# A change to a kernel

A Trainium2 kernel in raw Bass. Each change is traced through the code before it is run; then its result is given, and at the end why.

## The inputs

From the reference program:

~~~python
D_MODEL = 1024
BATCH = 1
SEQ = 512
DEPTH = 2
DEC_BATCH = 1
DEC_SEQ = 32
PAST_LEN = 128
CHUNK = 64
BAND_CHUNKS = 8
HEAD_DIM = 64
A_HEADS = 8
B_HEADS = 8
B_KEY_DIM = 64
B_VAL_DIM = 64
D_A = A_HEADS * HEAD_DIM
D_B = B_HEADS * B_KEY_DIM
AB_IN = 3 * D_A + 4 * D_B
REL_CLIP = 128
HGRN_BLOCK = 16
CONV_WIDTH = 3
N_GROUPS = 4
EXPERTS_PER_GROUP = 8
N_EXPERTS = N_GROUPS * EXPERTS_PER_GROUP
TOP_K_IN_GROUP = 2
D_EXPERT = 256
N_AB = (DEPTH + 1) // 2
N_C = DEPTH // 2
RMS_EPS = 1e-6
NEG_INF = -1e30
kernel_name = "chunk_band_hgrn2_shortconv_hmoe_step"
_drawn_inputs = setup_inputs
def setup_inputs(seed: int = 0) -> dict:
    key = jax.random.key(seed)
    ks = jax.random.split(key, 32)
    f32 = jnp.float32
    nrm = lambda k, shape, scale: jax.random.normal(k, shape, f32) * scale
    L_A = min(BAND_CHUNKS * CHUNK, PAST_LEN)
    return {
        "x_prompt": nrm(ks[0], (BATCH, SEQ, D_MODEL), 1.0),
        "x_sample": nrm(ks[1], (DEC_BATCH, DEC_SEQ, D_MODEL), 1.0),
        "cache_a_k": nrm(ks[2], (N_AB, DEC_BATCH, L_A, A_HEADS, HEAD_DIM), 1.0),
        "cache_a_v": nrm(ks[3], (N_AB, DEC_BATCH, L_A, A_HEADS, HEAD_DIM), 1.0),
        "state_hgrn": nrm(ks[4], (N_AB, DEC_BATCH, B_HEADS, B_KEY_DIM, B_VAL_DIM), 0.3),
        "state_conv": nrm(ks[5], (N_C, DEC_BATCH, CONV_WIDTH - 1, D_MODEL), 0.5),
        "norm_mix": 1.0 + nrm(ks[6], (DEPTH, D_MODEL), 0.01),
        "norm_ffn": 1.0 + nrm(ks[7], (DEPTH, D_MODEL), 0.01),
        "w_in_ab": nrm(ks[8], (N_AB, D_MODEL, AB_IN), D_MODEL ** -0.5),
        "w_out_ab": nrm(ks[9], (N_AB, D_A + D_B, D_MODEL), (D_A + D_B) ** -0.5),
        "q_norm": 1.0 + nrm(ks[10], (N_AB, HEAD_DIM), 0.01),
        "k_norm": 1.0 + nrm(ks[11], (N_AB, HEAD_DIM), 0.01),
        "rel_bias": nrm(ks[12], (N_AB, A_HEADS, 2 * REL_CLIP + 1), 0.1),
        "hgrn_lb_logits": nrm(ks[13], (N_AB + 1, D_B), 0.5),
        "hgrn_out_norm": 1.0 + nrm(ks[14], (N_AB, D_B), 0.01),
        "w_in_c": nrm(ks[15], (N_C, D_MODEL, 3 * D_MODEL), D_MODEL ** -0.5),
        "conv_w": nrm(ks[16], (N_C, CONV_WIDTH, D_MODEL), CONV_WIDTH ** -0.5),
        "w_out_c": nrm(ks[17], (N_C, D_MODEL, D_MODEL), D_MODEL ** -0.5),
        "w_group": nrm(ks[18], (DEPTH, D_MODEL, N_GROUPS), D_MODEL ** -0.5),
        "b_group": nrm(ks[19], (DEPTH, N_GROUPS), 0.01),
        "w_expert": nrm(ks[20], (DEPTH, D_MODEL, N_EXPERTS), D_MODEL ** -0.5),
        "b_expert": nrm(ks[21], (DEPTH, N_EXPERTS), 0.01),
        "w1": nrm(ks[22], (DEPTH, N_EXPERTS, D_MODEL, D_EXPERT), D_MODEL ** -0.5),
        "w3": nrm(ks[23], (DEPTH, N_EXPERTS, D_MODEL, D_EXPERT), D_MODEL ** -0.5),
        "w2": nrm(ks[24], (DEPTH, N_EXPERTS, D_EXPERT, D_MODEL), D_EXPERT ** -0.5),
    }
def setup_inputs(seed=0):
    import zlib
    import numpy as np
    out = dict(_drawn_inputs(seed))
    spreads = {}
    factors = {}
    for name, (base, spread) in spreads.items():
        noise = np.random.default_rng([zlib.crc32(name.encode()), seed]).standard_normal(out[name].shape)
        drawn = base * np.exp(spread * noise) if base else spread * noise
        out[name] = __import__('jax').numpy.asarray(drawn.astype(out[name].dtype))
    for name, factor in factors.items():
        out[name] = (out[name] * factor).astype(out[name].dtype)
    return out
~~~

## The kernel

This version passes the check below. Parts that the changes do not touch are left out, as marked.

~~~python
from contextlib import ExitStack
import numpy as np
import concourse.bass as bass
from concourse import mybir
F32 = mybir.dt.float32
F32R = mybir.dt.float32r
BF16 = mybir.dt.bfloat16
I32 = mybir.dt.int32
U32 = mybir.dt.uint32
ALU = mybir.AluOpType
ACT = mybir.ActivationFunctionType
AX = mybir.AxisListType
P = 128
D = 1024
KT = D // P
SEQ, DEC, PAST = 512, 32, 128
T = SEQ + DEC
NC = 5
ROWS = [128, 128, 128, 128, 32]
HALF = T // 2
NH, HD = 8, 64
DA = NH * HD
# ... lines 23 to 25 left out
PAIR = 2 * BLK
NPR = T // PAIR
EPS = 1e-6
NG, EPG = 4, 8
# ... lines 30 to 33 left out
NR = NG + NE
CONV_BANKS = [6, 4, 0, 6, 4]
GROUPS = [4, 3, 5, 6, 0, 1, 2]
HG = DA // 2
UNITS = [NC, NC, 4, 4, 4, 4, 4, 4, NC, NC, NC, NC, NC, NC]
UNIT_END = [sum(UNITS[:n + 1]) for n in range(14)]
FIRST = [end - units for end, units in zip(UNIT_END, UNITS)]
SHARED = range(FIRST[6], FIRST[11])
UNIT_BANK = [u % 2 if u in SHARED else u % 4 for u in range(UNIT_END[-1])]
MASKED = -1e30
DROP = 35
LOW = 32
SLOTS = [[2, 3, 0, 1, 4, 5], [0, 1, 2, 3, 4, 5]]
OQ = 4
OW = D // OQ
def hmoe_step(nc, x_prompt, x_sample, cache_a_k, cache_a_v, state_hgrn, state_conv, norm_mix, norm_ffn,
# ... lines 50 to 55 left out
    def at(name, kb, shape, dt=F32):
        return nc.alloc_sbuf_tensor_at(name, shape, dt, offset=BASE + int(kb * KB))
    def sem(name):
        return ctx.enter_context(nc.semaphore(name))
    with ctx:
# ... lines 61 to 68 left out
        def small(name, n, dt=F32):
            nonlocal sm
            t = at(name, sm, [P, n], dt)
            sm += -(-n * 4 // 32) * 32 / KB
            return t
        frame_no = small("frame_no", NC)
        frame_ok = small("frame_ok", NC)
        rev4 = small("rev4", NG)
        rev8 = small("rev8", EPG)
        epsc = small("epsc", 1)
# ... lines 79 to 91 stand in the diff
        hrs = small("hrs", 2 * NH)
        rsum = small("rsum", NC * NH)
        rinv = small("rinv", 2 * NH)
        nmaxs = small("nmaxs", NC * NH)
# ... lines 96 to 107 left out
        gmix = at("gmix", 28, [P, D])
        gffn = at("gffn", 32, [P, D])
        RING = 36
        w13 = [at(f"w13_{s}", RING + 24 * s, [P, 2, KT, DE]) for s in range(6)]
# ... lines 112 to 118 stand in the diff
        wab_hi = [at(f"wab_hi{s}", RING + 16 * s + 8, [P, KT, HG], F32R) for s in range(3)]
        xc_hi = at("xc_hi", 152, [P, KT, T], F32R)
        xp_lo = at("xp_lo", MISC + 20, [P, KT, T], F32R)
# ... lines 122 to 128 stand in the diff
        cumT = at("cumT", HI + 28.5, [P, 4, T])
        qdecT = at("qdecT", HI + 37, [P, 4, T])
        fT = at("fT", 132, [P, 4, T])
        gateT = at("gateT", 140.5, [P, 4, T])
        kcT = at("kcT", RING + 29, [P, 4, P])
        va = at("va", MISC, [P, NC, DA])
# ... lines 135 to 141 stand in the diff
        tmpS = at("tmpS", 30, [P, 4, HD])
        am = [at(f"am{i}", HI + 28.5 + i, [P, 2, 4, PAIR]) for i in range(NC)]
        kr = [at(f"kr{i}", MISC + 2 * i, [P, DA]) for i in range(NC)]
        ot = at("ot", HI + 45.5, [P, DA])
# ... lines 146 to 148 left out
        prT = [at(f"prT{i}", RING + 2 * i, [P, 4, P]) for i in range(2)]
        dg = at("dg", RING + 4, [P, 2, 4, P])
        rb = at("rb", RING + 8, [P, 4, P])
        zA = at("zA", RING + 10, [P, 4, P])
# ... lines 153 to 159 stand in the diff
        wo_hi = [[at(f"wo_hi{l}_{q}", OUT_W[l][q][1], [P, KT, OW], F32R) for q in range(OQ)] for l in range(2)]
        zA_hi = at("zA_hi", 188.5, [P, 4, T], F32R)
        zB_hi = at("zB_hi", 140.5, [P, 4, T], F32R)
        zB_lo = at("zB_lo", 132, [P, 4, T], F32R)
        zA_lo = at("zA_lo", 197, [P, 4, T], F32R)
        wr = at("wr", MISC + 36.5, [P, KT, NR])
# ... lines 166 to 208 left out
        bank = [banks[:, i, :] for i in range(8)]
        revs_dram = nc.dram_tensor("rev_bias_copies", [NH, 32, 640], F32, kind="Internal").ap()
        x_dram = [nc.dram_tensor(f"x_rows{i}", [T, D], F32, kind="Internal").ap() for i in range(2)]
        y_dram = [nc.dram_tensor(f"y_rows{i}", [2 * T * 2, 512], F32, kind="Internal").ap() for i in range(2)]
        tab_mm = sem("tab_mm"); rev_ok = sem("rev_ok")
# ... lines 214 to 220 stand in the diff
        w_hi = sem("w_hi"); w_lo = sem("w_lo")
        z_hi = sem("z_hi"); z_lo = sem("z_lo")
        z_mm = sem("z_mm"); z_free = [sem(f"z_free{b}") for b in range(4)]
        f_ok = sem("f_ok"); ln_ok = sem("ln_ok"); cum_ok = sem("cum_ok"); exp_ok = sem("exp_ok")
        hg_ok = sem("hg_ok")
        qsq_ok = sem("qsq_ok"); qms_ok = sem("qms_ok"); qrt_ok = sem("qrt_ok"); qk_ok = sem("qk_ok")
        v_ok = sem("v_ok"); out_dma = sem("out_dma"); sh_out = sem("sh_out"); qkT_mm = sem("qkT_mm"); qkT_ok = sem("qkT_ok")
        rb_dma = sem("rb_dma"); bias_in = sem("bias_in");
        cache_in = sem("cache_in"); kc_mm = sem("kc_mm"); kc_ok = sem("kc_ok"); st_in = sem("st_in")
        ko_mm = sem("ko_mm"); ko_ok = sem("ko_ok"); a_mm = sem("a_mm"); a_ok = sem("a_ok")
        u_mm = sem("u_mm"); st_ok = sem("st_ok"); o_mm = sem("o_mm"); osq_ok = sem("osq_ok"); hms_ok = sem("hms_ok")
        zt_ok = sem("zt_ok"); zt_mm = sem("zt_mm"); orms_ok = sem("orms_ok"); zB_ok = sem("zB_ok")
        s_mm = sem("s_mm"); s_ok = sem("s_ok"); p_ok = sem("p_ok"); pT_mm = sem("pT_mm")
        pT_a = sem("pT_a"); pT_d = sem("pT_d"); pv_mm = sem("pv_mm"); dg_ok = sem("dg_ok"); rb_mm = sem("rb_mm"); rb_ok = sem("rb_ok"); zn_ok = sem("zn_ok")
        zAh_ok = sem("zAh_ok"); zA_ok = sem("zA_ok")
# ... lines 236 to 252 left out
        NXT = 2 * NC
# ... lines 254 to 262 left out
        def freed(unit, b):
            return len([u for u in range(unit + 1) if UNIT_BANK[u] == b])
# ... lines 265 to 271 left out
        def bc(ap, shape):
            return ap.to_broadcast(shape)
        zeroed = []
        @block.sync
        def _(sp):
            def x_load(c):
                src = x_prompt[0, c * P:(c + 1) * P, :] if c < 4 else x_sample[0, :, :]
                sp.dma_start(H[0:ROWS[c], c, :], src).then_inc(rows_in[c], 16)
            def group_load(n, parts=1):
                first = GROUPS[n // 2] * DA + (n % 2) * HG
                kt = KT // parts
                for i in range(parts):
                    sp.dma_start(wab[n % 3][:, i * kt:(i + 1) * kt, :],
                                 w_in_ab[0, i * kt * P:(i + 1) * kt * P, first:first + HG].rearrange("(k p) n -> p k n", p=P)).then_inc(wab_in[n % 3], 16)
            x_load(0)
            sp.dma_start(gmix[:], norm_mix[0:1, :].partition_broadcast(P)).then_inc(gmix_in, 16)
            group_load(0, 2)
            for c in range(1, NC):
                x_load(c)
# ... lines 291 to 300 stand in the diff
            sp.dma_start(revs_dram[:, :, 0:639], bc(rev[:, 0:639].unsqueeze(1), [NH, 32, 639])).then_inc(rb_dma, 16)
            for n in range(3, 14):
                sp.wait_ge(z_mm, UNIT_END[n - 3])
# ... lines 304 to 311 left out
            sp.dma_start(nk_s[0, 0, 0:PAST - DEC], cache_a_k[0, 0, DEC:]).then_inc(out_dma, 16)
            sp.dma_start(nv_s[0, 0, 0:PAST - DEC], cache_a_v[0, 0, DEC:]).then_inc(out_dma, 16)
            sp.wait_ge(qk_ok, 4 * NC)
# ... lines 315 to 328 stand in the diff
            out_load(0, 0)
            sp.dma_start(kc[:], cache_a_k[0, 0].rearrange("t h d -> t (h d)")).then_inc(cache_in, 16)
            sp.dma_start(vc[:], cache_a_v[0, 0].rearrange("t h d -> t (h d)")).then_inc(cache_in, 16)
            def w13_load(l, e, s, done):
                for part, w in enumerate((w1, w3)):
                    sp.dma_start(w13[s][:, part, :, :], w[l, bass.ds(e, 1)].rearrange("e (p k) f -> p (e k) f", p=P)).then_inc(done, 16)
            def w2_load(l, e, s, done):
                sp.dma_start(w2s[s][:], w2[l, bass.ds(e, 1)].rearrange("e (a p) n -> p (e a) n", p=P)).then_inc(done, 16)
# ... lines 337 to 342 left out
            def first_load(l, j):
                for part in range(2):
                    expert_load(l, j, part)
            def router_load(l):
                sp.dma_start(wr[:, :, 0:NG], w_group[l].rearrange("(p k) n -> p k n", p=P)).then_inc(wr_in, 16)
                sp.dma_start(wr[:, :, NG:NR], w_expert[l].rearrange("(p k) n -> p k n", p=P)).then_inc(wr_in, 16)
                sp.dma_start(biasr[:, 0:NG], b_group[l:l + 1, :].partition_broadcast(P)).then_inc(wr_in, 16)
                sp.dma_start(biasr[:, NG:NR], b_expert[l:l + 1, :].partition_broadcast(P)).then_inc(wr_in, 16)
# ... lines 351 to 354 left out
            def mixture(l):
                for c in range(NC):
                    sp.wait_ge(xn_ok, NC * (2 * l + 1) + c + 1)
# ... lines 358 to 364 stand in the diff
                for e in range(6, NE):
                    sp.wait_ge(h_mm, l * NE + e - 5)
# ... lines 367 to 369 left out
                if l == 0:
                    sp.wait_ge(g_mm, 2 * PAIRS)
                    sp.dma_start(gmix[:], norm_mix[1:2, :].partition_broadcast(P)).then_inc(gmix_in, 16)
                    sp.wait_ge(w2_in[SLOTS[0][(NE - 1) % 6]], 16 * fetched(0, NE - 1))
# ... lines 374 to 394 left out
            sp.wait_ge(s_ok, NC * NH)
# ... lines 396 to 401 left out
            first_load(0, 0)
            out_load(0, 3)
            sp.wait_ge(op_mm, NC)
# ... lines 405 to 412 stand in the diff
            sp.wait_ge(lg_mm, 2)
            router_load(1)
# ... lines 415 to 429 left out
            sp.wait_ge(op_mm, OQ * NC + NC)
            out_load(1, 2)
            sp.wait_ge(op_mm, OQ * NC + 2 * NC)
            with nc.allow_non_contiguous_dma(reason="two frames of each feature"):
                for j, dst in enumerate((nconv_p, nconv_s)):
# ... lines 435 to 442 stand in the diff
                dst = y_prompt[0, c * P:(c + 1) * P, :] if c < 4 else y_sample[0, :, :]
                sp.dma_start(dst, H[0:ROWS[c], c, :]).then_inc(out_dma, 16)
            sp.wait_ge(out_dma, 16 * (10 + NC))
        @block.gpsimd
        def _(pool):
# ... lines 448 to 482 left out
            def split(raw, hi, lo):
# ... lines 484 to 487 left out
                for r, x, y in zip(raw, hi, lo):
                    last = pool.tensor_tensor(y, r, x.bitcast(F32), ALU.subtract)
                last.then_inc(w_lo, 1)
# ... lines 491 to 497 stand in the diff
            split([wo[0][0][:]], [wo_hi[0][0][:]], [wo_lo[0][0][:]])
            for l in range(2):
                def fetch(i, index, done):
                    pool.indirect_dma_start(xr[i][:, :], None, x_dram[l][:, :], bass.IndirectOffsetOnAxis(ap=index.bitcast(U32), axis=0),
                                            bounds_check=T - 1, oob_is_err=False).then_inc(done, 16)
                def scatter(i, index, done):
                    pool.indirect_dma_start(y_dram[l][:, :], bass.IndirectOffsetOnAxis(ap=index.bitcast(U32), axis=0),
                                            ys[i][:, :], None, bounds_check=4 * T - 1, oob_is_err=False).then_inc(done, 16)
# ... lines 506 to 536 left out
        def _(pe):
            def idle_products(b, count):
# ... lines 539 to 547 stand in the diff
                if n == 2:
                    low = CONV_BANKS[c]
                if n == 0 and c > 1:
                    pe.wait_ge(xt_d, NC * n + c - 1)
                if n == 2 and c > 2:
                    pe.wait_ge(xt_d, NC * n + c - 2)
                for half in range(2):
                    if n % 2 == 1 and c > 1:
                        pe.wait_ge(xt_a if half == 0 else xt_d, NC * n + c - 1)
                    for kk in range(4):
                        k = 4 * half + kk
                        last = pe.transpose(bank[low + half][:, kk * P:kk * P + ROWS[c]], (XN, XF)[n % 2][0:ROWS[c], c, k * P:(k + 1) * P],
                                            ident[0:ROWS[c], 0:ROWS[c]])
                    last.then_inc(xt_mm, 1)
            def norm_transposes(n):
                for c in range(NC):
                    norm_transpose(n, c)
            def unit(n, a):
# ... lines 566 to 589 left out
                if u_ == 0:
                    pe.wait_ge(w_lo, 1)
                    for k in range(KT):
                        last = term(wl, xc_hi, k, start=False, stop=k == KT - 1)
                last.then_inc(z_mm, 1)
            norm_transpose(0, 0)
            norm_transpose(0, 1)
            for c in range(NC):
                pe.wait_ge(xt_a, c + 1)
                pe.wait_ge(xt_d, c + 1)
# ... lines 600 to 607 stand in the diff
                    norm_transpose(0, c + 2)
            def rows_T(i):
                kind, c = divmod(i, NC)
                src = (q_tok, k_tok)[kind]
                pe.wait_ge(qk_ok, 2 * NC * kind + NC + c + 1)
                if i >= 2:
                    pe.wait_ge(qkT_ok, i - 1)
# ... lines 615 to 642 left out
            def hgrn_updates(c):
# ... lines 644 to 650 left out
                for m in range(4):
                    for r in range(ROWS[c] // PAIR):
                        rows = slice(PAIR * r, PAIR * r + PAIR)
# ... lines 654 to 658 left out
            def hgrn_out(c):
# ... lines 660 to 666 left out
                for m in range(4):
                    out = [bank[6 + par][:, m * HD:(m + 1) * HD] for par in range(2)]
                    for r in range(n // PAIR):
                        rows = slice(PAIR * r, PAIR * r + PAIR)
# ... lines 671 to 680 left out
            def hgrn_T(c):
                n = ROWS[c]
                pe.wait_ge(zt_ok, c + 1)
                pe.wait_ge(st_ok, min(c + 2, NC))
                for m in range(4):
                    last = pe.transpose(bank[2][:, m * P:m * P + n], ot[0:n, m * P:(m + 1) * P], ident[0:n, 0:n])
                last.then_inc(zt_mm, 1)
            for n in range(1, 14):
                pe.wait_ge(w_lo, n + 1)
                for a in range(UNITS[n]):
                    unit(n, a)
                    beside = FIRST[n] + a - SHARED.start
                    if 1 <= beside <= NC:
                        hgrn_keys(beside - 1)
                        hgrn_products(beside - 1)
                    if beside == 6:
# ... lines 697 to 707 stand in the diff
            def cached_T():
                pe.wait_ge(cache_in, 32)
# ... lines 710 to 712 left out
            def scores(j):
# ... lines 714 to 717 left out
                else:
                    pe.wait_ge(qkT_ok, 2 * NC)
                    for b in range(4):
                        pe.wait_ge(z_free[b], freed(UNIT_END[-1] - 1, b))
                if c == 4:
                    pe.wait_ge(kc_ok, 1)
                heads = [slice(64 * par, 64 * par + 64) for par in range(2)]
# ... lines 725 to 779 left out
            def project_out(n, z, w, split_ok, splits):
                for i in range(OQ * NC):
# ... lines 782 to 786 left out
                    if i >= 4:
                        pe.wait_ge(op_add, OQ * NC * n + i - 3)
                    for k in range(KT):
                        for j, (a, b) in enumerate(((0, 0), (1, 0), (0, 1))):
# ... lines 791 to 810 stand in the diff
                    p0, t0 = (0, c * P) if c < 2 else (64, (c - 2) * P)
                    last = pe.transpose(bank[2 + p0 // 64][0:ROWS[c], c * NR:(c + 1) * NR], lgT[p0:p0 + NR, t0:t0 + ROWS[c]], ident[p0:p0 + NR, p0:p0 + NR])
                last.then_inc(lg_mm, 1)
                idle_products(4, 26)
# ... lines 815 to 938 left out
        def _(act):
            act.nop().then_inc(ys_ok, 2)
            def square(n, c):
                if n == 0:
                    act.wait_ge(rows_in[c], 16)
                    if c == NC - 1:
                        act.wait_ge(const_ok, 1)
# ... lines 946 to 961 stand in the diff
                    act.activation(wab_hi[n % 3][:], wab[n % 3][:], ACT.Copy).then_inc(w_hi, 1)
            def mixer_in_hi(n, chunks=range(NC)):
                for c in chunks:
                    low = 6 - 2 * (c % 2) if n == 0 else CONV_BANKS[c]
                    for half in range(2):
                        act.wait_ge(xt_mm, NXT * n + 2 * c + half + 1)
                        last = act.activation(xc_hi[:, 4 * half:4 * half + 4, c * P:c * P + ROWS[c]],
                                              bank[low + half][:, :].rearrange("p (k t) -> p k t", k=4)[:, :, 0:ROWS[c]], ACT.Copy)
                    last.then_inc(xt_a, 1)
# ... lines 971 to 998 left out
            for n in range(6):
# ... lines 1000 to 1002 left out
                if n == 3:
                    act.wait_ge(cum_ok, 6)
                    act.activation(fT[:], cumT[:], ACT.Exp).then_inc(exp_ok, 1)
                    act.activation(cumT[:], cumT[:], ACT.Exp, scale=-1.0).then_inc(exp_ok, 1)
                    act.activation(dec[:], dec[:], ACT.Exp).then_inc(exp_ok, 1)
                dst, fn = ((fT, ACT.Sigmoid), (qdecT, ACT.Silu), (gateT, ACT.Silu))[n // 2]
                group_hi(n + 3)
                for b in range(4):
                    un = FIRST[n + 2] + b
                    m, half = 2 * (n % 2) + b // 2, b % 2
                    act.wait_ge(z_mm, un + 1)
                    act.activation(dst[:, m, half * HALF:(half + 1) * HALF], bank[UNIT_BANK[un]][:, 0:HALF], fn).then_inc(z_free[UNIT_BANK[un]], 1)
                    if 1 <= un - SHARED.start <= NC:
                        hgrn_key_rows(un - SHARED.start - 1)
            for i in range(4 * NC):
                un = 34 + i
                n = ROWS[i % NC]
# ... lines 1020 to 1031 stand in the diff
                    hgrn_root(i // 3)
            for i in range(2 * NC):
                un, (hh_, c) = 54 + i, divmod(i, NC)
                if c == 0:
                    group_hi(13 + hh_)
                act.wait_ge(z_mm, un + 1)
                act.activation(va[0:ROWS[c], c, hh_ * HG:(hh_ + 1) * HG], bank[UNIT_BANK[un]][0:ROWS[c], 0:HG], ACT.Copy).then_inc(z_free[UNIT_BANK[un]], 1)
                act.wait_ge(z_free[UNIT_BANK[un]], freed(un, UNIT_BANK[un]))
                act.nop().then_inc(v_ok, 1)
            NP = NC * NH // 2
            def soft(i):
# ... lines 1043 to 1047 left out
                act.activation(pr[i % 2][0:n, 0:w], sneg[i % 2][0:n, 0:w], ACT.Exp, bias=nmaxs[0:n, i:i + 1], scale=-1.0,
                               accum_out=rsum[0:n, i:i + 1]).then_inc(p_ok, 1)
# ... lines 1050 to 1060 left out
            for t in range(NP + 4):
# ... lines 1062 to 1078 left out
                if t == 1:
                    act.wait_ge(zB_ok, NC)
                    act.activation(zB_hi[:], zB[:], ACT.Copy).then_inc(z_hi, 1)
                if t == 9:
                    act.wait_ge(kc_mm, 1)
                    act.activation(kcT[:], bank[7][:, :].rearrange("p (m t) -> p m t", m=4), ACT.Copy).then_inc(kc_ok, 1)
            def out_hi(l, q):
                act.wait_ge(*out_arrived(l, q))
                act.activation(wo_hi[l][q][:], wo[l][q][:], ACT.Copy).then_inc(w_hi, 1)
            def mixture(l):
                if l == 0:
# ... lines 1090 to 1097 stand in the diff
                act.activation(rt[3][:, :, 0:NG], rt[3][:, :, 0:NG], ACT.Exp).then_inc(ex_ok, 1)
                act.wait_ge(ge_ok, 2 * l + 2)
                act.activation(c1[5][:], c1[5][:], ACT.Exp).then_inc(ex_ok, 1)
# ... lines 1101 to 1143 left out
            for m in range(KT):
                for half in range(2):
                    act.wait_ge(c_mm, 2 * m + half + 1)
                    act.activation(hc[half][:], bank[3 * half + 2][:, 0:HALF], ACT.Copy).then_inc(hc_ok, 1)
                    act.wait_ge(cg_ok, 2 * m + half + 3)
                    act.activation(g_hi[m // 4][:, m % 4, half * HALF:(half + 1) * HALF], gst[:, half, :], ACT.Copy).then_inc(z_hi, 1)
# ... lines 1150 to 1154 left out
        @block.vector
        def _(dve):
            tie = Chain(dve, dch)
# ... lines 1158 to 1181 stand in the diff
                    dve.wait_ge(xt_a, NC * n + c + 1)
                    for half in range(2):
                        last = dve.tensor_tensor(lo[:, 4 * half:4 * half + 4, t],
                                                 bank[low + half][:, :].rearrange("p (k t) -> p k t", k=4)[:, :, 0:ROWS[c]],
                                                 xc_hi[:, 4 * half:4 * half + 4, t].bitcast(F32), ALU.subtract)
                    last.then_inc(xt_d, 1)
            def vb_copy(hh_, c):
                un = FIRST[hh_] + c
                dve.wait_ge(z_mm, un + 1)
                dve.tensor_copy(vb[0:ROWS[c], c, hh_ * HG:(hh_ + 1) * HG], bank[un % 4][0:ROWS[c], 0:HG]).then_inc(z_free[un % 4], 1)
            norm(0, 0)
            norm(0, 1)
            for c in range(NC):
                mixer_in_lo(0, xp_lo, [c])
                if c + 2 < NC:
                    norm(0, c + 2)
# ... lines 1198 to 1204 stand in the diff
            dve.tensor_copy(rev[:, 384:639], rel[:, 2 * REL - 1:0:-1])
            dve.tensor_copy(rev[:, 0:384], bc(rel[:, 2 * REL:2 * REL + 1], [NH, 384])).then_inc(rev_ok, 1)
            tie(dve.tensor_tensor(lb[:], lbl[:, 0:4], lbl[:, 4:8], ALU.max))
            dve.tensor_tensor(lbe[:].rearrange("p (r m) -> p r m", r=2), lbl.rearrange("p (r m) -> p r m", r=2),
                              bc(lb[:].unsqueeze(1), [P, 2, 4]), ALU.subtract).then_inc(lbm_ok, 1)
            for c in range(NC):
                vb_copy(1, c)
            dve.wait_ge(lbe_ok, 1)
            tie(dve.tensor_tensor(lbs[:], lbe[:, 0:4], lbe[:, 4:8], ALU.add))
# ... lines 1214 to 1221 stand in the diff
            tie(dve.tensor_scalar(row_low[:, 1:2], row_low[:, 0:1], 2.0, None, ALU.mult))
            tie(dve.tensor_scalar(row_no[:, 0:NC], frame_no[:], row_low[:, 0:1], 1.0 / LOW, ALU.subtract, ALU.mult))
            for i in (1, 0):
                tie(dve.tensor_scalar(row_no[:, NC * i:NC * i + NC], row_no[:, 0:NC], float(T // LOW * i - DROP), None, ALU.add))
            tie(dve.tensor_copy(upper_b[:], upper[:]))
            tie(dve.tensor_copy(ones_b[:], ones[:]))
            for b in range(4):
                dve.wait_ge(z_free[b], freed(UNIT_END[3] - 1, b))
            for m in range(4):
                dve.tensor_scalar(fT[:, m, :], fT[:, m, :], lbs[:, m:m + 1], lb[:, m:m + 1], ALU.mult, ALU.add).then_inc(f_ok, 1)
            dve.wait_ge(f_ok, 4)
            dve.tensor_scalar(kinT[:], fT[:], -1.0, 1.0, ALU.mult, ALU.add).then_inc(f_ok, 1)
            dve.wait_ge(ln_ok, 1)
            for m in range(4):
                dve.tensor_tensor_scan(cumT[:, m, :], reset[:], fT[:, m, :], 0.0, ALU.mult, ALU.add).then_inc(cum_ok, 1)
# ... lines 1237 to 1272 left out
            def hgrn_gate(c):
                n = ROWS[c]
                t = slice(c * P, c * P + n)
                dve.wait_ge(zt_mm, c + 1)
                dve.tensor_tensor(zB[:, :, t], bank[2].rearrange("p (m t) -> p m t", m=4)[:, :, 0:n],
                                  gateT[:, :, t], ALU.mult).then_inc(zB_ok, 1)
# ... lines 1279 to 1298 left out
            dve.wait_ge(rb_dma, 32)
# ... lines 1300 to 1304 left out
            for b in range(2):
                dve.wait_ge(z_free[b], freed(UNIT_END[7] - 1, b))
            for m in range(4):
# ... lines 1308 to 1347 stand in the diff
            tie(dve.memset(bias[0:CH, :, 512 - CH:512], MASKED))
            NP = NC * NH // 2
            def score_max(i):
# ... lines 1351 to 1356 left out
                dve.tensor_tensor_reduce(out=sneg[i % 2][0:n, 0:w], in0=bank[i % 2][0:n, 0:w], in1=bias[0:n, h, b0:b0 + w],
                                         scale=-1.0, scalar=-MASKED, op0=ALU.add, op1=ALU.min,
                                         accum_out=nmaxs[0:n, i:i + 1]).then_inc(s_ok, 1)
# ... lines 1360 to 1369 left out
            def sums_diagonal(c):
                n = ROWS[c]
                sl = slice((c % 2) * NH, (c % 2 + 1) * NH)
# ... lines 1373 to 1405 left out
            def out_lo(l, q):
                dve.wait_ge(w_hi, 15 + OQ * l + q)
                dve.tensor_tensor(wo_lo[l][q][:], wo[l][q][:], wo_hi[l][q][:].bitcast(F32), ALU.subtract).then_inc(w_lo, 1)
            def residual(n):
                for i in range(OQ * NC):
                    s, c = divmod(i, NC)
                    dve.wait_ge(op_mm, OQ * NC * n + i + 1)
                    h = H[0:ROWS[c], c, s * OW:(s + 1) * OW]
                    dve.tensor_tensor(h, bank[i % 4][0:ROWS[c], 0:OW], h, ALU.add).then_inc(op_add, 1)
                    if i in (1, 7, 11):
                        out_lo(n, (1, 7, 11).index(i) + 1)
                    if s == OQ - 1:
                        dve.wait_ge(op_add, OQ * NC * n + i + 1)
                        dve.nop().then_inc(h_ok, 1)
# ... lines 1420 to 1425 stand in the diff
                tie(dve.memset(lg[:], 0.0))
                dve.wait_ge(lg_mm, 2 * l + 1)
                dve.tensor_copy(lgT[64:64 + NR, :], bank[0][64:64 + NR, 0:T - 2 * P]).then_inc(lgT_ok, 1)
# ... lines 1429 to 1434 left out
                dve.tensor_tensor(lg[0:DEC, 4, :], z[1][0:DEC, 4, :], biasr[0:DEC, :], ALU.add).then_inc(lg_ok, 1)
# ... lines 1436 to 1445 left out
                four = [P, NC, NG, EPG]
# ... lines 1447 to 1480 left out
                dve.tensor_scalar(c1[7][:, 0:1], c1[7][:, 0:1], 1.0, None, ALU.add).then_inc(rk_ok, 1)
# ... lines 1482 to 1490 left out
            def hot_slots(i):
                full = [P, NC, 2 * CAP]
                return dve.tensor_tensor(hot_slot[:, NC * i:NC * i + NC, :], bc(rank[:, NC * i:NC * i + NC].unsqueeze(2), full),
                                         bc(slot_no[:].unsqueeze(1), full), ALU.is_equal)
# ... lines 1495 to 1501 stand in the diff
                    return dve.tensor_copy(xgT[i][:, 4 * b:4 * b + 4, :].rearrange("p k s -> p (k s)"), bank[b][:, :])
                dve.wait_ge(g_mm, 2 * PAIRS * l + 2)
# ... lines 1504 to 1629 left out
~~~

## The check

Each version is built for the chip and then run in the instruction-level simulator with its race detector on. The run must end, and the outputs must be finite and agree with the reference within bounds. A version can fail by a data race, a semaphore race, a deadlock, NaN or inf, wrong values, a read of memory that it has not written, or a refusal by the build. The simulator fills memory that was never written with NaN and refuses most reads of bytes that still belong to an earlier tile.

## Change 1, to the kernel above

~~~diff
--- before.py
+++ after.py
@@ -79,13 +79,13 @@
         ssq = small("ssq", NC)
         rms = small("rms", NC)
         rstd = small("rstd", NC)
-        tabs = small("tabs", 12 + 3 * KT)
+        tabs = small("tabs", 13 + 3 * KT)
         lbe = small("lbe", 8)
         lb = small("lb", 4)
         lbs = small("lbs", 4)
         lbl, onorm, convw = tabs[:, 0:8], tabs[:, 8:12], tabs[:, 12:12 + 3 * KT]
         warm = small("warm", 1)
-        qgain = small("qgain", HD)
+        qgain = small("qgain", 1)
         kgain = small("kgain", HD)
         hss = small("hss", 2 * NH)
         hms = small("hms", 2 * NH)
@@ -112,7 +112,7 @@
         w2s = [at(f"w2_{s}", RING + 24 * s + 16, [P, 2, D]) for s in range(6)]
         XN = at("XN", 132, [P, NC, D])
         XF = at("XF", 152, [P, NC, D])
-        XT = at("XT", 132, [P, KT, T])
+        XT = [at(f"XT{l}", RING + 24 * SLOTS[l][3], [P, KT, T]) for l in range(2)]
         MISC = 169
         wab = [at(f"wab{s}", RING + 16 * s, [P, KT, HG]) for s in range(3)]
         wab_lo = [at(f"wab_lo{s}", RING + 16 * s, [P, KT, HG], F32R) for s in range(3)]
@@ -122,7 +122,7 @@
         HI = RING + 48
         q_tok = at("q_tok", HI, [P, NC, DA])
         k_tok = at("k_tok", HI + 10, [P, NC, DA])
-        tab_rows = at("tab_rows", HI + 10, [12 + 3 * KT, P])
+        tab_rows = at("tab_rows", HI + 10, [13 + 3 * KT, P])
         rel = at("rel", HI + 11, [NH, 2 * REL + 1])
         rev = at("rev", HI + 12.5, [NH, 640])
         kinT = at("kinT", HI + 20, [P, 4, T])
@@ -135,7 +135,7 @@
         vb = at("vb", MISC + 10, [P, NC, DA])
         qT = at("qT", HI, [P, NC, 4, P])
         kT = at("kT", HI + 28.5, [P, 4, T])
-        bias = at("bias", 152, [P, NH, 512])
+        bias = at("bias", RING + 32, [P, NH, 512])
         zB = at("zB", HI + 20, [P, 4, T])
         reset = at("reset", HI + 45.5, [P, T])
         st = [at(f"st{g}", HI + 10 + g if g < 10 else 132 + g - 10 if g < 18 else 31, [P, 4, HD]) for g in range(NPR + 2)]
@@ -153,7 +153,7 @@
         kc = at("kc", RING + 12, [P, DA])
         vc = at("vc", RING + 14, [P, DA])
         qsq = [at(f"qsq{i}", 149 + i, [P, HG]) for i in range(2)]
-        OUT_W = [[(RING + 32, RING + 40), (152, 160), (RING + 32, RING + 40), (172, 180)],
+        OUT_W = [[(152, 160), (RING + 32, RING + 40), (152, 160), (172, 180)],
                  [(RING + 65, RING + 73), (152, 160), (RING + 65, RING + 73), (189.5, 197.5)]]
         wo = [[at(f"wo{l}_{q}", OUT_W[l][q][0], [P, KT, OW]) for q in range(OQ)] for l in range(2)]
         wo_lo = [[at(f"wo_lo{l}_{q}", OUT_W[l][q][0], [P, KT, OW], F32R) for q in range(OQ)] for l in range(2)]
@@ -214,7 +214,7 @@
         gmix_in = sem("gmix_in"); gffn_in = sem("gffn_in"); tab_in = sem("tab_in");
         pool_c = sem("pool_c"); const_ok = sem("const_ok")
         h_ok = sem("h_ok")
-        sq_done = sem("sq_done"); ms_ok = sem("ms_ok"); rt_ok = sem("rt_ok")
+        sq_done = sem("sq_done"); rt_ok = sem("rt_ok")
         xn_ok = sem("xn_ok"); xt_mm = sem("xt_mm"); xt_a = sem("xt_a"); xt_d = sem("xt_d")
         dch = sem("dch"); ach = sem("ach")
         wab_in = [sem(f"wab_in{s}") for s in range(3)]
@@ -291,10 +291,11 @@
             sp.dma_start(tab_rows[0:8, :], hgrn_lb_logits.rearrange("r (m p) -> (r m) p", p=P)).then_inc(tab_in, 16)
             sp.dma_start(tab_rows[8:12, :], hgrn_out_norm[0].rearrange("(m p) -> m p", p=P)).then_inc(tab_in, 16)
             sp.dma_start(tab_rows[12:12 + 3 * KT, :], conv_w[0].rearrange("j (k p) -> (j k) p", p=P)).then_inc(tab_in, 16)
+            for i in range(2):
+                sp.dma_start(tab_rows[12 + 3 * KT:13 + 3 * KT, i * HD:(i + 1) * HD], q_norm[0:1, :]).then_inc(tab_in, 16)
             group_load(1)
             sp.dma_start(rel[:], rel_bias[0]).then_inc(rb_dma, 16)
             group_load(2)
-            sp.dma_start(qgain[:], q_norm[0:1, :].partition_broadcast(P)).then_inc(gffn_in, 16)
             sp.dma_start(kgain[:], k_norm[0:1, :].partition_broadcast(P)).then_inc(gffn_in, 16)
             sp.dma_start(gffn[:], norm_ffn[0:1, :].partition_broadcast(P)).then_inc(gffn_in, 16)
             sp.wait_ge(rev_ok, 1)
@@ -315,14 +316,13 @@
             sp.dma_start(nk_p[0, 0].rearrange("(c p) h d -> p c (h d)", p=P), k_tok[:, 0:4, :]).then_inc(out_dma, 16)
             sp.dma_start(nk_s[0, 0, PAST - DEC:].rearrange("t h d -> t (h d)"), k_tok[0:DEC, 4, :]).then_inc(out_dma, 16)
             sp.wait_ge(rb_dma, 32)
-            sp.wait_ge(z_mm, UNIT_END[-1])
+            sp.wait_ge(z_mm, UNIT_END[11])
             for a in range(4):
                 sp.dma_start(bias[32 * a:32 * a + 32, :, :],
                              bass.AP(revs_dram.tensor, P - 1 - 32 * a, [[639, 32], [32 * 640, NH], [1, 512]])).then_inc(bias_in, 16)
             sp.wait_ge(v_ok, 2 * NC)
             sp.dma_start(nv_p[0, 0].rearrange("(c p) h d -> p c (h d)", p=P), va[:, 0:4, :]).then_inc(out_dma, 16)
             sp.dma_start(nv_s[0, 0, PAST - DEC:].rearrange("t h d -> t (h d)"), va[0:DEC, 4, :]).then_inc(out_dma, 16)
-            sp.wait_ge(zB_ok, NC)
             def out_load(l, q):
                 w = (w_out_ab, w_out_c)[l]
                 sp.dma_start(wo[l][q][:], w[0, :, q * OW:(q + 1) * OW].rearrange("(k p) n -> p k n", p=P)).then_inc(out_arrived(l, q)[0], 16)
@@ -358,7 +358,8 @@
                     sp.dma_start(x_dram[l][c * P:c * P + ROWS[c], :], XF[0:ROWS[c], c, :]).then_inc(x_out, 16)
                 sp.wait_ge(x_out, 16 * NC * (l + 1))
                 sp.wait_ge(lg_mm, 2 * l + 1)
-                first_load(l, 4)
+                for j in (3, 4):
+                    first_load(l, j)
                 for i in range(2):
                     sp.wait_ge(xr_in[i], 16 * (PAIRS // 2 * l + 1))
                 first_load(l, 5)
@@ -405,8 +406,7 @@
             out_load(0, 2)
             first_load(0, 1)
             sp.wait_ge(op_mm, 3 * NC)
-            for j in (2, 3):
-                first_load(0, j)
+            first_load(0, 2)
             mixture(0)
             sp.dma_start(gffn[:], norm_ffn[1:2, :].partition_broadcast(P)).then_inc(gffn_in, 16)
             sp.wait_ge(lg_ok, 1)
@@ -435,8 +435,7 @@
                     for r in range(2):
                         sp.dma_start(dst[0, 0, r, :].rearrange("(k p) -> p k", p=P), tails[:, j, :, r]).then_inc(out_dma, 16)
             sp.wait_ge(op_mm, OQ * NC + 3 * NC)
-            for j in (2, 3):
-                first_load(1, j)
+            first_load(1, 2)
             mixture(1)
             for c in range(NC):
                 sp.wait_ge(h_ok, 3 * NC + c + 1)
@@ -491,7 +490,10 @@
                 split.n += 1
             for n in range(14):
                 pool.wait_ge(w_hi, n + 1)
-                pool.tensor_tensor(wab_lo[n % 3][:], wab[n % 3][:], wab_hi[n % 3][:].bitcast(F32), ALU.subtract).then_inc(w_lo, 1)
+                for k in range(0, KT, 2):
+                    last = pool.tensor_tensor(wab_lo[n % 3][:, k:k + 2, :], wab[n % 3][:, k:k + 2, :],
+                                              wab_hi[n % 3][:, k:k + 2, :].bitcast(F32), ALU.subtract)
+                last.then_inc(w_lo, 1)
             split.n = 14
             pool.wait_ge(zB_ok, NC)
             pool.wait_ge(wo_in[0], 16)
@@ -539,9 +541,9 @@
                 for _ in range(count):
                     pe.matmul(bank[b][:, 0:P], ident[:], ident[:], start=True, stop=True)
             def norm_transpose(n, c):
+                if n % 2 == 1 and c == 4:
+                    idle_products(1, 6)
                 pe.wait_ge(xn_ok, NC * n + c + 1)
-                if n % 2 == 1 and c >= 2:
-                    idle_products(1, 14 if c == 2 else 3)
                 if n == 0 and c == 0:
                     pe.wait_ge(pool_c, zeroed[0])
                 low = 6 if c % 2 == 0 else 4
@@ -600,8 +602,8 @@
                 if c == 0:
                     pe.wait_ge(w_hi, 1)
                 if c == NC - 1:
-                    pe.wait_ge(tab_in, 16 * 3)
-                    rows = 12 + 3 * KT
+                    pe.wait_ge(tab_in, 16 * 5)
+                    rows = 13 + 3 * KT
                     pe.transpose(bank[4][:, 0:rows], tab_rows[:, :], ident[0:rows, 0:rows]).then_inc(tab_mm, 1)
                 unit(0, c)
                 if c + 2 < NC:
@@ -697,11 +699,13 @@
                         hgrn_updates(0)
                     if 8 <= beside <= 20 and beside % 3 == 2:
                         c = (beside - 8) // 3
+                        if c > 0:
+                            hgrn_T(c - 1)
                         hgrn_out(c)
                         if c + 1 < NC:
                             hgrn_updates(c + 1)
-                    if 10 <= beside <= 22 and beside % 3 == 1:
-                        hgrn_T((beside - 10) // 3)
+                    if beside == 22:
+                        hgrn_T(NC - 1)
                     if n >= 12:
                         rows_T(NC * (n - 12) + a)
             NP = NC * NH // 2
@@ -791,20 +795,23 @@
                             last = pe.matmul(bank[i % 4][0:ROWS[c], 0:OW], z(a, k)[:, c * P:c * P + ROWS[c]], w(b, k, s),
                                              start=k == 0 and j == 0, stop=k == KT - 1 and j == 2)
                     last.then_inc(op_mm, 1)
+                    if s == OQ - 1 and c >= 2:
+                        norm_transpose(2 * n + 1, c - 2)
             def z_ab(part, k):
                 return ((zA_hi, zA_lo), (zB_hi, zB_lo))[k // 4][part][:, k % 4, :]
             z_ab.arrived = lambda c: pe.wait_ge(zA_ok, c + 1)
             pe.wait_ge(z_lo, 1)
             project_out(0, z_ab, lambda part, k, s: (wo_hi, wo_lo)[part][0][s][:, k, :], w_lo, 15)
             def mixture(l):
-                norm_transposes(2 * l + 1)
+                for c in (3, 4):
+                    norm_transpose(2 * l + 1, c)
                 pe.wait_ge(xt_a, NC * (2 * l + 2))
                 pe.wait_ge(xt_d, NC * (2 * l + 2))
                 pe.wait_ge(op_add, OQ * NC * (l + 1))
                 pe.wait_ge(wr_in, 64 * (l + 1))
                 for k in range(KT):
                     for p0, t in ((0, slice(0, 2 * P)), (64, slice(2 * P, T))):
-                        last = pe.matmul(bank[0][p0:p0 + NR, 0:t.stop - t.start], wr[:, k, :], XT[:, k, t], start=k == 0, stop=k == KT - 1)
+                        last = pe.matmul(bank[0][p0:p0 + NR, 0:t.stop - t.start], wr[:, k, :], XT[l][:, k, t], start=k == 0, stop=k == KT - 1)
                 last.then_inc(lg_mm, 1)
                 pe.wait_ge(lgT_ok, 2 * l + 2)
                 for c in range(NC):
@@ -946,16 +953,15 @@
                 else:
                     act.wait_ge(h_ok, NC * (n - 1) + c + 1)
                 act.activation(junk[:], H[:, c, :], ACT.Square, accum_out=ssq[:, c:c + 1]).then_inc(sq_done, 1)
-                act.wait_ge(ms_ok, NC * n + c + 1)
-                act.activation(rms[:, c:c + 1], rms[:, c:c + 1], ACT.Sqrt).then_inc(rt_ok, 1)
+                act.wait_ge(sq_done, NC * n + c + 1)
+                act.activation(rms[:, c:c + 1], ssq[:, c:c + 1], ACT.Sqrt, bias=epsc[:, 0:1], scale=1.0 / D).then_inc(rt_ok, 1)
             def squares(n):
                 for c in range(NC):
                     square(n, c)
-            def xt_low(n):
-                for c in range(NC):
-                    act.wait_ge(xt_mm, NXT * n + 2 * c + 1)
-                    act.activation(XT[:, 0:4, c * P:c * P + ROWS[c]],
-                                   bank[6 - 2 * (c % 2)][:, :].rearrange("p (k t) -> p k t", k=4)[:, :, 0:ROWS[c]], ACT.Copy).then_inc(xt_a, 1)
+            def xt_copy(n, c, half, done):
+                act.wait_ge(xt_mm, NXT * n + 2 * c + half + 1)
+                act.activation(XT[n // 2][:, 4 * half:4 * half + 4, c * P:c * P + ROWS[c]],
+                               bank[6 - 2 * (c % 2) + half][:, :].rearrange("p (k t) -> p k t", k=4)[:, :, 0:ROWS[c]], ACT.Copy).then_inc(done, 1)
             def group_hi(n):
                 if n < 14:
                     act.wait_ge(wab_in[n % 3], 16 * (n // 3 + 1 + (n % 3 == 0)))
@@ -1020,12 +1026,21 @@
                 if i % NC == 0:
                     group_hi(9 + i // NC)
                 act.wait_ge(z_mm, un + 1)
-                if i >= 2:
-                    act.wait_ge(qms_ok, i - 1)
-                act.activation(qsq[i % 2][0:n, :], bank[UNIT_BANK[un]][0:n, 0:HG], ACT.Square).then_inc(qsq_ok, 1)
-                act.wait_ge(qms_ok, i + 1)
-                sl = slice((i % 2) * NH, (i % 2) * NH + NH // 2)
-                act.activation(hms[0:n, sl], hms[0:n, sl], ACT.Sqrt).then_inc(qrt_ok, 1)
+                if i >= 4:
+                    act.wait_ge(qms_ok, i - 3)
+                b, c = UNIT_BANK[un], i % NC
+                sl, heads = 4 * (i % 4), NH // 2
+                if i == 2 * NC:
+                    act.wait_ge(rb_dma, 32)
+                    act.wait_ge(o_mm, 3)
+                for h in range(heads):
+                    last = act.activation(qsq[i % 2][0:n, h * HD:(h + 1) * HD], bank[b][0:n, h * HD:(h + 1) * HD], ACT.Square,
+                                          accum_out=hss[0:n, sl + h:sl + h + 1])
+                last.then_inc(qsq_ok, 1)
+                lo = (i // NC % 2) * HG
+                act.activation((q_tok if i < 2 * NC else k_tok)[0:n, c, lo:lo + HG], bank[b][0:n, 0:HG], ACT.Copy).then_inc(z_free[b], 1)
+                act.wait_ge(qsq_ok, i + 1)
+                act.activation(hms[0:n, sl:sl + heads], hss[0:n, sl:sl + heads], ACT.Sqrt, bias=epsc[0:n, 0:1], scale=1.0 / HD).then_inc(qrt_ok, 1)
                 if i // 3 < NC and i % 3 == 0:
                     hgrn_square(i // 3)
                 if i // 3 < NC and i % 3 == 1:
@@ -1090,8 +1105,14 @@
                     act.wait_ge(w_lo, 15)
                 for q in range(1, OQ):
                     out_hi(l, q)
-                squares(2 * l + 1)
-                xt_low(2 * l + 1)
+                for c in range(NC):
+                    square(2 * l + 1, c)
+                    if c >= 2:
+                        xt_copy(2 * l + 1, c - 2, 0, xt_a)
+                        xt_copy(2 * l + 1, c - 2, 1, xt_d)
+                xt_copy(2 * l + 1, 3, 0, xt_a)
+                xt_copy(2 * l + 1, 3, 1, xt_d)
+                xt_copy(2 * l + 1, 4, 0, xt_a)
                 act.wait_ge(lg_mm, 2 * l + 1)
                 act.activation(lgT[0:NR, 0:2 * P], bank[0][0:NR, 0:2 * P], ACT.Copy).then_inc(lgT_ok, 1)
                 act.wait_ge(ge_ok, 2 * l + 1)
@@ -1158,24 +1179,21 @@
             dve.nop().then_inc(hh_ok, 2)
             dve.nop().then_inc(cg_ok, 2)
             def by_rows(ap):
-                return ap.rearrange("p (q k) -> p k q", k=KT)
+                return ap.rearrange("p (q k) -> p q k", k=KT)
             def norm(n, c):
                 gain = gmix if n % 2 == 0 else gffn
-                dve.wait_ge(sq_done, NC * n + c + 1)
-                dve.tensor_scalar(rms[:, c:c + 1], ssq[:, c:c + 1], 1.0 / D, EPS, ALU.mult, ALU.add).then_inc(ms_ok, 1)
                 dve.wait_ge(rt_ok, NC * n + c + 1)
                 tie(dve.reciprocal(rstd[:, c:c + 1], rms[:, c:c + 1]))
                 if c == 0:
                     dve.wait_ge(gmix_in if n % 2 == 0 else gffn_in, 16 * (n // 2 + 1 + 2 * (n % 2)))
                 x, h, g = (XN, XF)[n % 2][:, c, :], H[:, c, :], gain[:]
                 if n % 2 == 1:
-                    x, h, g = x.rearrange("p (k q) -> p k q", k=KT), by_rows(h), by_rows(g)
+                    x, h, g = x.rearrange("p (k q) -> p q k", k=KT), by_rows(h), by_rows(g)
                 dve.scalar_tensor_tensor(x, h, rstd[:, c:c + 1], g, ALU.mult, ALU.mult).then_inc(xn_ok, 1)
-            def xt_high(n):
-                for c in range(NC):
-                    dve.wait_ge(xt_mm, NXT * n + 2 * c + 2)
-                    dve.tensor_copy(XT[:, 4:8, c * P:c * P + ROWS[c]],
-                                    bank[7 - 2 * (c % 2)][:, :].rearrange("p (k t) -> p k t", k=4)[:, :, 0:ROWS[c]]).then_inc(xt_d, 1)
+            def xt_high(n, c):
+                dve.wait_ge(xt_mm, NXT * n + 2 * c + 2)
+                dve.tensor_copy(XT[n // 2][:, 4:8, c * P:c * P + ROWS[c]],
+                                bank[7 - 2 * (c % 2)][:, :].rearrange("p (k t) -> p k t", k=4)[:, :, 0:ROWS[c]]).then_inc(xt_d, 1)
             def mixer_in_lo(n, lo, chunks=range(NC)):
                 for c in chunks:
                     low, t = 6 - 2 * (c % 2) if n == 0 else CONV_BANKS[c], slice(c * P, c * P + ROWS[c])
@@ -1198,7 +1216,7 @@
                 if c >= 2:
                     vb_copy(0, c - 2)
             dve.wait_ge(tab_mm, 1)
-            tie(dve.tensor_copy(tabs[:], bank[4][:, 0:12 + 3 * KT]))
+            tie(dve.tensor_copy(tabs[:], bank[4][:, 0:13 + 3 * KT]))
             vb_copy(0, 3)
             vb_copy(0, 4)
             dve.wait_ge(rb_dma, 16)
@@ -1214,8 +1232,8 @@
             tie(dve.reciprocal(lbs[:], lbs[:]))
             tie(dve.tensor_tensor(lb[:], lbe[:, 0:4], lbs[:], ALU.mult))
             tie(dve.tensor_scalar(lbs[:], lb[:], -1.0, 1.0, ALU.mult, ALU.add))
-            dve.wait_ge(gffn_in, 16 * 3)
-            tie(dve.tensor_scalar(qgain[:], qgain[:], HD ** -0.5, None, ALU.mult))
+            dve.wait_ge(gffn_in, 16 * 2)
+            tie(dve.tensor_scalar(qgain[:], tabs[:, 12 + 3 * KT:13 + 3 * KT], HD ** -0.5, None, ALU.mult))
             dve.wait_ge(const_ok, 1)
             tie(dve.tensor_reduce(tri_mask[:], blk_mask[:].rearrange("p (r t) -> p t r", t=PAIR), AX.X, ALU.add))
             tie(dve.scalar_tensor_tensor(row_low[:, 0:1], quarter[:], -float(LOW), frame_no[:, 0:1], ALU.mult, ALU.add))
@@ -1308,40 +1326,41 @@
                 tie(dve.tensor_scalar(gateT[:, m, :], gateT[:, m, :], onorm[:, m:m + 1], None, ALU.mult))
             for i in range(4 * NC):
                 un, c, n = 34 + i, i % NC, ROWS[i % NC]
-                dst, gain = (q_tok, qgain) if i < 2 * NC else (k_tok, kgain)
-                sl = slice((i % 2) * NH, (i % 2) * NH + NH // 2)
+                sl = slice(4 * (i % 4), 4 * (i % 4) + NH // 2)
                 four = [n, NH // 2, HD]
                 lo = (i // NC % 2) * HG
-                d = dst[0:n, c, lo:lo + HG].rearrange("p (h d) -> p h d", d=HD)
-                if i == 2 * NC:
-                    dve.wait_ge(rb_dma, 32)
-                dve.wait_ge(qsq_ok, i + 1)
-                tie(dve.tensor_reduce(hss[0:n, sl], qsq[i % 2][0:n, :].rearrange("p (h d) -> p h d", d=HD), AX.X, ALU.add))
-                dve.tensor_scalar(hms[0:n, sl], hss[0:n, sl], 1.0 / HD, EPS, ALU.mult, ALU.add).then_inc(qms_ok, 1)
+                d = (q_tok if i < 2 * NC else k_tok)[0:n, c, lo:lo + HG].rearrange("p (h d) -> p h d", d=HD)
+                if i % 3 == 0 and 0 < i // 3 < NC:
+                    hgrn_gate(i // 3 - 1)
                 dve.wait_ge(qrt_ok, i + 1)
-                tie(dve.reciprocal(hrs[0:n, sl], hms[0:n, sl]))
-                b = UNIT_BANK[un]
-                dve.tensor_tensor(d, bank[b][0:n, 0:HG].rearrange("p (h d) -> p h d", d=HD),
-                                  bc(hrs[0:n, sl].unsqueeze(2), four), ALU.mult).then_inc(z_free[b], 1)
-                dve.wait_ge(z_free[b], freed(un, b))
-                dve.tensor_tensor(d, d, bc(gain[0:n, :].unsqueeze(1), four), ALU.mult).then_inc(qk_ok, 1)
+                dve.reciprocal(hrs[0:n, sl], hms[0:n, sl]).then_inc(qms_ok, 1)
+                dve.wait_ge(qms_ok, i + 1)
+                scaled = dve.tensor_tensor(d, d, bc(hrs[0:n, sl].unsqueeze(2), four), ALU.mult)
+                if i < 2 * NC:
+                    scaled.then_inc(qk_ok, 1)
+                else:
+                    tie(scaled)
+                    dve.tensor_tensor(d, d, bc(kgain[0:n, :].unsqueeze(1), four), ALU.mult).then_inc(qk_ok, 1)
                 c, step = divmod(i, 3)
                 if c < NC and step == 0:
                     if c + 1 < NC:
                         hgrn_chain(c + 1, 0)
                     hgrn_sums(c)
-                if c < NC and step == 1:
                     if c + 1 < NC:
                         hgrn_chain(c + 1, 1)
+                if c < NC and step == 1:
                     hgrn_norm(c)
-                if c < NC and step == 2:
+                if c == NC - 1 and step == 2:
                     hgrn_gate(c)
             def rows_T(i):
                 kind, c = divmod(i, NC)
                 src = bank[6 + i % 2][:, :].rearrange("p (m t) -> p m t", m=4)[:, :, 0:ROWS[c]]
                 dst = kT[:, :, c * P:c * P + ROWS[c]] if kind else qT[:, c, :, 0:ROWS[c]]
                 dve.wait_ge(qkT_mm, i + 1)
-                dve.tensor_copy(dst, src).then_inc(qkT_ok, 1)
+                if kind:
+                    dve.tensor_copy(dst, src).then_inc(qkT_ok, 1)
+                else:
+                    dve.tensor_scalar(dst, src, qgain[:, 0:1], None, ALU.mult).then_inc(qkT_ok, 1)
             for i in range(2 * NC):
                 rows_T(i)
             dve.wait_ge(bias_in, 16 * 4)
@@ -1420,6 +1439,7 @@
                         if c > 0:
                             norm(2 * n + 1, c - 1)
                 norm(2 * n + 1, NC - 1)
+                xt_high(2 * n + 1, NC - 1)
             residual(0)
             def route(l):
                 lgg, lge = lg[:, :, 0:NG], lg[:, :, NG:NR].rearrange("p c (g j) -> p c g j", g=NG)
@@ -1495,7 +1515,6 @@
             def row_numbers():
                 return dve.scalar_tensor_tensor(yidx[:], found[:, 0:NE], 2.0 * LOW, found[:, 3 * NE:4 * NE], ALU.mult, ALU.add)
             def mixture(l):
-                xt_high(2 * l + 1)
                 route(l)
                 E = l * NE
                 def xg_high(i, b=1):
~~~

### Trace

1. Inventory, in the diff's order.
- `tabs` grows to 37 words, `qgain` shrinks to one column.
- `XT` becomes two buffers at `RING + 24 * SLOTS[l][3]`.
- `tab_rows` gets 37 partitions.
- `bias` moves to `RING + 32`, and `OUT_W[0]` swaps its places.
- `ms_ok` goes.
- SP: two `q_norm` rows go on `tab_in`, and the `qgain` broadcast on `gffn_in` is removed. The bias wait is lowered to `UNIT_END[11]`, the `zB_ok` wait is removed, and the loads of expert j=3 move into `mixture`.
- Pool: the `wab_lo` subtraction is cut into four.
- PE: `idle_products(1, 6)` is moved, the `tab_in` count becomes 5, `hgrn_T` moves, and norm transposes enter `project_out`. The router reads `XT[l]`.
- ACT: the square root takes its scale and bias itself, `xt_copy` increments `xt_a` and `xt_d`, and q/k squares use `accum_out` and copy rows to `q_tok`/`k_tok`.
- DVE: `by_rows` views change, `norm` is shorter, `xt_high` does one chunk, the `gffn_in` wait for gains becomes `16 * 2`, the q/k loop works in place, and `rows_T` applies `qgain`.

2. Table space. `small` rounds to 32 bytes: 36 words are 144 bytes, rounded to 160, and 37 words are 148, also 160. `qgain` falls from 256 to 32 bytes. `tab_rows` takes 512 bytes per partition from `HI + 10`, and `rel` begins 1 KiB further on. No new overlap arises here.

3. Is column 36 of `tabs` written before it is read? Two DMAs put `q_norm` in halves 0:64 and 64:128 of row 36. `tab_in` gets 3 + 2 = 5 increments, and PE waits `16 * 5`. The transpose writes 37 columns of bank 4 and DVE copies `bank[4][:, 0:13 + 3 * KT]`. Partition p of the column holds `q_norm[p % 64]`. A transposed q block holds two heads of 64 features, so `tensor_scalar(dst, src, qgain[:, 0:1], ...)` multiplies by the right gain. The [P, 1] operand is legal beside a PSUM source.

4. `bias`, 8 * 512 * 4 = 16 KiB, now spans 68 to 84. Before, that range held `wab[2]` (68 to 76) and `wab_hi[2]` (76 to 84). Groups with n % 3 == 2 are 2, 5, 8 and 11. Is the last reader finished? `sp.wait_ge(z_mm, UNIT_END[11])` covers group 11's products, and these follow its split. This closes. `out_load(0, 0)` now goes to 152..160, which was `xc_hi`. It follows `sp.wait_ge(v_ok, 2 * NC)`, which needs every unit's product, so the removed `zB_ok` wait does not leave `xc_hi` exposed.

5. `XT[0]` starts at 36 + 24 * 1 = 60 and takes 17 KiB, to 77. It covers part of `wo[0][1]` (68..76) and `wo_hi[0][1]` (76..84). Its first write follows `xt_mm` of norm 1, chunk 0, which PE issues after product i = 17; quarter 1 was read by i = 5..9. In-order matmul completion closes that. Expert j = 3 uses slot 1, and its load now stands behind `sp.wait_ge(lg_mm, 2 * l + 1)`, so the router has read `XT[0]`.

6. Semaphore counts touched by the removed `qgain` DMA. `gffn_in` was raised before by `qgain`, `kgain` and `gffn`: 48. The fourth, `norm_ffn[1:2]`, brought 64. Now the early ones are `kgain` and `gffn`: 32. The gain wait was changed, `dve.wait_ge(gffn_in, 16 * 2)`, and it passes.

7. Is the other waiter adjusted? In `norm`, the unchanged line reads `dve.wait_ge(gmix_in if n % 2 == 0 else gffn_in, 16 * (n // 2 + 1 + 2 * (n % 2)))`. For n = 0 it is `gmix_in` ≥ 16, and for n = 2 it is 32, both still met. For n = 1 it is 16 * (0 + 1 + 2) = 48. For n = 3 it is 16 * (1 + 1 + 2) = 64. The old total fits 48 and 64 exactly, so the printed lines account for every increment. The new totals are 32, and 48 after the second `gffn` load.

8. Can the third increment arrive before the n = 1 wait has to pass? It comes from SP after `mixture(0)`. Inside `mixture(0)`, for c = 0, SP runs `sp.wait_ge(xn_ok, NC * (2 * l + 1) + c + 1)`, that is `xn_ok` ≥ 6. The sixth `xn_ok` is raised by `scalar_tensor_tensor` of `norm(1, 0)`, which stands behind the DVE wait for 48. DVE waits for SP and SP waits for DVE.

9. State of the other queues at that point. `norm(1, 0)` is called in `residual(0)` at s = 3, c = 1, i = 16. PE runs on to i = 17 and then enters `norm_transpose(1, 0)`, where `pe.wait_ge(xn_ok, 6)` blocks. SP's `op_mm` ≥ 15 has passed, so it does stand in `mixture(0)`. ACT continues through `square(1, 1)` and blocks on `h_ok` for c = 2, since DVE does not go on. No printed queue raises `gffn_in` any more.

10. Remaining places: would anything fail earlier? In the q/k loop, un = 34 + i. ACT's four `accum_out` squares fill `hss` columns 4 * (i % 4) onward, 16 columns in all. `qsq_ok` ≥ i + 1 precedes the Sqrt. Reuse of the columns waits `qms_ok` ≥ i - 3, raised by the reciprocal that reads `hms`. DVE waits `qrt_ok` before touching `d`. The Copy into `d` is older on ACT's strict FIFO queue than that Sqrt.

11. At i = 10 ACT first writes `k_tok`, over `rev` and the early states. `rb_dma` ≥ 32 covers `rev`. `o_mm` ≥ 3 covers states of chunks 0 to 2. PE's `hgrn_out(2)` is at beside = 14, while un = 44 is beside = 18, so there is no cycle. The left-out lines of `hgrn_out` and `hgrn_norm` are not printed, so their use of `hss` is undecided.

12. `hgrn_T(c - 1)` now runs just before `hgrn_out(c)`, with the last at beside 22. DVE's gate for c - 1 moves to the head of i = 3c, before `hgrn_sums(c)`. Each transpose precedes the gate's `zt_mm` wait in PE order, and nothing printed turns it into a circle.

13. `by_rows` and the x view both become "p q k", so the elements pair as before. The bank 1 idle products in `norm_transpose(1, 4)` follow the wait for chunk 3's `xn_ok`, which lies behind DVE's reads of bank 1 at i = 17. The chunk-4 `xt_d` from DVE needs chunk-4 transposes, so it cannot satisfy the earlier waits for it.

14. Weighing. The cycle in steps 7 and 8 does not depend on the schedule: 32 is all that can arrive, and 48 is required. Nothing printed before it shows a certain fault; the unseen hgrn lines leave a small chance of a race reported sooner. The forecast is that the run stops in `residual(0)` with DVE on `gffn_in`, PE and SP on `xn_ok`, and ACT on `h_ok`.

Verdict before the run: it deadlocks (chance of passing: 3 in 100).

### Result

The version deadlocked.

~~~text
DeadlockException: Deadlock detected!
simulate(): machine quiescent with 54 timeline(s) still parked — deadlock:
  core 0 I-1065: parked on SemWait { wait: SyncWait { sync_type: semaphore, id: 210, ant_name: Some("ix_ok"), wait_mode: sem_ge_imm, wait_value: Some(1), wait_reg: None }, receive_overhead_ns: 8 }
  core 0 I-11287: parked on SemWait { wait: SyncWait { sync_type: semaphore, id: 103, ant_name: Some("gffn_in"), wait_mode: sem_ge_imm, wait_value: Some(48), wait_reg: None }, receive_overhead_ns: 7 }
  core 0 I-370: parked on SemWait { wait: SyncWait { sync_type: semaphore, id: 110, ant_name: Some("xn_ok"), wait_mode: sem_ge_imm, wait_value: Some(6), wait_reg: None }, receive_overhead_ns: 0 }
  core 0 I-4831: parked on SemWait { wait: SyncWait { sync_type: semaphore, id: 110, ant_name: Some("xn_ok"), wait_mode: sem_ge_imm, wait_value: Some(6), wait_reg: None }, receive_overhead_ns: 29 }
[cut]
~~~

## Trying a fix

Steps 6 to 8 found this fault. `I-11287` is parked on `gffn_in` >= 48, the wait of `norm(1, 0)`. Both queues parked on `xn_ok` >= 6 need its increment. The repair must ask for 32 at n = 1 and 48 at n = 3. The message is cut.

~~~diff
--- before.py
+++ after.py
@@ -1186,5 +1186,5 @@
                 tie(dve.reciprocal(rstd[:, c:c + 1], rms[:, c:c + 1]))
                 if c == 0:
-                    dve.wait_ge(gmix_in if n % 2 == 0 else gffn_in, 16 * (n // 2 + 1 + 2 * (n % 2)))
+                    dve.wait_ge(gmix_in if n % 2 == 0 else gffn_in, 16 * (n // 2 + 1 + n % 2))
                 x, h, g = (XN, XF)[n % 2][:, c, :], H[:, c, :], gain[:]
                 if n % 2 == 1:
~~~

The new counts are 16 and 32 for `gmix_in`, 32 and 48 for `gffn_in`. At n = 1 `kgain` and the first `gffn` load give 32; the third load follows the normalised chunks, so it cannot race with that wait. The remaining risk is a second fault behind the deadlock: `XT` over expert slots, the interleaved transposes, or the second layer. The printed lines order these reuses, and only left-out accesses stay open, so a pass is more likely. Chance of passing: 80 in 100.

The patched version passed the check.

The pass confirms that 32 and 48 are thresholds which `gffn_in` reaches, and that the printed and left-out lines hold no second fault that the check finds; the patched version was not run on a chip. The patch cures the fault: the wait still covers both early loads. It gives up no overlap and no part of the change, and the gain wait already stands at `16 * 2`.

## Why change 1 failed

A threshold must be reachable by increments that do not depend on the waiter passing that wait. The rule comes from the code: here the count can be made up only by DMAs that are issued without DVE's progress past the wait in `norm(1, 0)`. Before the change the `qgain` broadcast supplied the third early increment, so the formula in `norm` fitted. A chip would hang as well (not run); the Trainium skill's page "Debugging Trainium Hangs" names unsatisfiable semaphore waits as a usual cause.

The trace in hindsight. The forecast was right, and by the real cause: steps 6 to 8 hold. Step 5 is false in "It covers part of `wo[0][1]` (68..76)": `XT[0]` runs from 60 to 77, so it covers all of that buffer and the first KiB of `wo_hi[0][1]`. Its conclusion stands, since products 5 to 9 read both before product 17. Step 1 is inexact in saying that `idle_products(1, 6)` is moved: the change also replaces the 14, 3 and 3 products of chunks 2, 3 and 4 by six at chunk 4 alone. Nothing in the forecast rests on that. Step 11 left the use of `hss` in the left-out hgrn lines undecided; the patched version has those lines unchanged, so the check finds no fault there. The same pass settles the moved `bias`, the swapped `OUT_W[0]` and the moved `hgrn_T` for the simulator. The trace named no second fault, and the pass showed none.

To carry over. When a DMA that increments a shared semaphore is removed or moved to another one, recompute every wait on that semaphore, including thresholds built by a formula in a helper, and check that the increments a wait needs do not themselves depend on the waiter passing it.
